# A change to a kernel

A Trainium2 kernel in raw Bass. Each change is traced through the code before it is run; then its result is given, and at the end why.

## The inputs

From the reference program:

~~~python
D_MODEL = 1024
BATCH = 1
SEQ = 512
DEPTH = 1
HEAD_DIM = 64
ATTN_HEADS = 8
ATTN_W = ATTN_HEADS * HEAD_DIM
CONV_W = 256
MEM_HEADS = 4
MEM_W = MEM_HEADS * HEAD_DIM
MIX_W = ATTN_W + CONV_W + MEM_W
N_MEM = 256
DILATED_PATTERNS = ((128, 1), (512, 4), (2048, 16))
ROPE_THETA = 500000.0
ROT_DIM = HEAD_DIM // 4
CONV_K = 31
FFN_CONV_K = 3
D_FF = 2816
IN_COLS = 3 * ATTN_W + 2 * CONV_W + MEM_W
SPLITS = (ATTN_W, 2 * ATTN_W, 3 * ATTN_W, 3 * ATTN_W + 2 * CONV_W)
NORM_EPS = 1e-6
NEG_INF = -1e30
DEPTH_2 = 2
FOX_HEADS = 8
NSA_HEADS = 8
NSA_KV_HEADS = 2
NSA_GROUP = NSA_HEADS // NSA_KV_HEADS
CMP_BLOCK = 32
CMP_STRIDE = 16
CMP_HIDDEN = 4 * HEAD_DIM
SEL_BLOCK = 64
SEL_TOPK = 16
WINDOW = 512
Q_BLOCK = 128
ROPE_DIM = HEAD_DIM // 4
D_FF_2 = 4 * D_MODEL
RMS_EPS = 1e-6
FORGET_BIAS_INIT = 3.0
FORCE_SCORE = 1e6
NEG_BIG = -1e30
FOX_W = FOX_HEADS * HEAD_DIM
NSA_W = NSA_HEADS * HEAD_DIM
KV_W = NSA_KV_HEADS * HEAD_DIM
D_IN = sum(SPLITS_2)
def setup_inputs(seed=0):
    out = dict(first_inputs(seed))
    for name, value in second_inputs(seed + 1).items():
        if name != "x":
            out[name + "_2"] = value
    return out
def setup_inputs(seed=0):
    import zlib
    import numpy as np
    out = dict(_drawn_inputs(seed))
    spreads = {}
    factors = {'mix_norm_g': 6.98,
     'mem_norm_g': 8.0,
     'q_norm_g': 8.0,
     'k_norm_g': 8.0,
     'mq_norm_g': 8.0,
     'mk_norm_g': 8.0,
     'conv_dw_b': 4.167,
     'conv_ln_g': 6.126,
     'conv_ln_b': 7.287,
     'ffn_norm_g': 3.717,
     'ffn_dw_b': 3.722,
     'norm_mix_2': 7.44,
     'b_forget_2': 5.378,
     'cmp_pos_2': 8.0,
     'cmp_b1_2': 8.0,
     'cmp_b2_2': 8.0,
     'norm_mlp_2': 3.831,
     'norm_final_2': 2.867}
    for name, (base, spread) in spreads.items():
        noise = np.random.default_rng([zlib.crc32(name.encode()), seed]).standard_normal(out[name].shape)
        drawn = base * np.exp(spread * noise) if base else spread * noise
        out[name] = __import__('jax').numpy.asarray(drawn.astype(out[name].dtype))
    for name, factor in factors.items():
        out[name] = (out[name] * factor).astype(out[name].dtype)
    return out
~~~

## The kernel

This version passes the check below. Parts that the changes do not touch are left out, as marked.

~~~python
import numpy as np
import concourse.bass as bass
from concourse import mybir
from contextlib import ExitStack
P = 128
S = 512
D = 1024
DC = D // P
HD = 64
NMEM = 256
CONV_K, CONV_W = 31, 256
HALO = CONV_K // 2
# ... lines 13 to 19 left out
RING = 3
B_IN1, B_OUT1, B_UP1, B_DOWN1 = 0, 22, 30, 74
DOWN1_BLOCKS = 3
B_L = B_DOWN1 + DC * DOWN1_BLOCKS
# ... lines 24 to 30 stand in the diff
_PAR = [("mix_g", 8), ("mem_g", 8), ("q_g", 1), ("k_g", 1), ("mq_g", 1), ("mk_g", 1), ("inv_freq", 1),
        ("eps", 1), ("eps64", 1), ("ffn_g", 8), ("conv_w", 2 * CONV_K), ("conv_b", 2), ("ln_g", 2), ("ln_b", 2), ("ffn_w", 44 * 3),
        ("ffn_b", 44), ("norm_final", 8)]
for _l in range(LAYERS):
# ... lines 35 to 41 left out
NPAR = _at
EARLY = PAR["ffn_g"][0]
def build(nc, xT, memT, positions, wstream, params, fconst, bconst, lncount, trig2, out):
# ... lines 45 to 48 left out
    with ctx:
        KIB = 1024
        base = 16512
        def at(name, shape, dtype, offset):
            return nc.alloc_sbuf_tensor_at(name, [P, *shape], dtype, offset=base + offset)
        def sem(name):
            return ctx.enter_context(nc.semaphore(name))
        w_raw = at("w_raw", [RING, 1024], f32, 0)
# ... lines 57 to 59 left out
        hn_hi = at("hn_hi", [DC, S], f32r, 52 * KIB)
        hn_lo = at("hn_lo", [DC, S], f32r, 68 * KIB)
        R = 84 * KIB
        T = R + 88 * KIB
# ... lines 64 to 67 left out
        km = at("km", [2, 2, NMEM], f32, R + 36 * KIB)
        vm = at("vm", [2, 256], f32, R + 40 * KIB)
        conv_in = at("conv_in", [2, S + 2 * HALO], f32, R + 42 * KIB)
        lnr = at("lnr", [S], f32, T + 12 * KIB)
# ... lines 72 to 77 stand in the diff
        srow = at("srow", [2, S], f32, R + 75 * KIB)
        vt1 = at("vt1", [2, S], f32, R + 75 * KIB)
        cos1 = at("cos1", [S], f32, R + 79 * KIB)
        sin1 = at("sin1", [S], f32, R + 81 * KIB)
        mem_x = at("mem_x", [DC, NMEM], f32, R)
        mn_hi = at("mn_hi", [DC, NMEM], f32r, R + 51 * KIB)
        mn_lo = at("mn_lo", [DC, NMEM], f32r, R + 59 * KIB)
        angle = at("angle", [3, S], f32, R + 8 * KIB)
        pos_i = at("pos_i", [S], dt.int32, R + 14 * KIB)
# ... lines 87 to 121 left out
        sq = at("sq", [2, S], f32, T)
        rt = at("rt", [S], f32, T + 4 * KIB)
        ri = at("ri", [S], f32, T + 6 * KIB)
        tmp = at("tmp", [3, S], f32, T + 8 * KIB)
        t1 = at("t1", [S], f32, T + 14 * KIB)
        acc = t1
# ... lines 128 to 135 left out
        Q = T + 16 * KIB
        par = at("par", [NPAR], f32, Q)
        Q += (NPAR * 4 + 31) // 32 * 32
        fc = at("fc", [5 * P + S + 32], f32, Q)
# ... lines 140 to 142 left out
        neg_g = at("neg_g", [2], f32, Q)
# ... lines 144 to 155 left out
        def pcol(name, i=0, n=1):
            a = PAR[name][0] + i
            return par[:, a:a + n]
        ps = [ctx.enter_context(nc.psum_tensor(f"bank{i}", [P, S], f32)) for i in range(8)]
        w_loaded = [sem(f"w_loaded{i}") for i in range(RING)]
        zero_set, w_rounded, w_split, blocks_done = sem("zero_set"), sem("w_rounded"), sem("w_split"), sem("blocks_done")
        x_loaded = [sem(f"x_loaded{n}") for n in range(4)]
        mem_loaded, par_loaded, mask_loaded, pos_loaded, lnc_loaded = (
# ... lines 164 to 170 stand in the diff
        act_took, dve_took, dve_chain, act_chain = (
            sem(n) for n in ("act_took", "dve_took", "dve_chain", "act_chain"))
        qk_sq, qk_sum, qk_var, qk_rt, qk_ri, qk_wide, qk_row, qk_raw, qk_final, rope_sum = (
            sem(n) for n in ("qk_sq", "qk_sum", "qk_var", "qk_rt", "qk_ri", "qk_wide", "qk_row", "qk_raw", "qk_final",
                             "rope_sum"))
        rotated, roped, v_turned, v_kept = sem("rotated"), sem("roped"), sem("v_turned"), sem("v_kept")
        trig_angle, trig_ready = sem("trig_angle"), sem("trig_ready")
        scored, row_min, row_exp, p_turned, p_kept, pv_done, o_kept = (
            sem(n) for n in ("scored", "row_min", "row_exp", "p_turned", "p_kept", "pv_done", "o_kept"))
        conv_taps, ln_sum, ln_centred, ln_sq, ln_rt, ln_full, ln_hi, ln_lo = (
            sem(n) for n in ("conv_taps", "ln_sum", "ln_centred", "ln_sq", "ln_rt", "ln_full", "ln_hi", "ln_lo"))
        o_turned, o_hi, o_lo = sem("o_turned"), sem("o_hi"), sem("o_lo")
        ff_lin, ff_silu, ff_full, ff_sq, ff_hi, ff_lo = (
            sem(n) for n in ("ff_lin", "ff_silu", "ff_full", "ff_sq", "ff_hi", "ff_lo"))
        mix_full, mix_rounded, mix_split = sem("mix_full"), sem("mix_rounded"), sem("mix_split")
        fg_turned, fg_abs, fg_exp, fg_log, fg_cum, fg_parts = (
            sem(n) for n in ("fg_turned", "fg_abs", "fg_exp", "fg_log", "fg_cum", "fg_parts"))
        cmp_full, cmp_out, cmp_biased, cmp_rot, cmp_kept = (
            sem(n) for n in ("cmp_full", "cmp_out", "cmp_biased", "cmp_rot", "cmp_kept"))
        c_scored, c_shift, c_exp, c_prob, c_turned, c_kept, c_pv, c_o = (
            sem(n) for n in ("c_scored", "c_shift", "c_exp", "c_prob", "c_turned", "c_kept", "c_pv", "c_o"))
        trig2_loaded, out_full, out_stored = sem("trig2_loaded"), sem("out_full"), sem("out_stored")
# ... lines 193 to 197 left out
        def tile(kind, i, block, n, bank=None):
# ... lines 199 to 202 left out
        IN1 = []
        for n, (kind, i) in enumerate(IN1_ORDER):
            IN1.append(tile(kind, i, B_IN1 + n, 1, n if n < 4 else (n - 4) % 3))
        QK = {t: e for e, t in enumerate(t for t in IN1 if tiles[t][0] in ("q", "k", "qm", "km"))}
        ROPE = {t: n for n, t in enumerate(t for t in IN1 if tiles[t][0] in ("q", "k"))}
# ... lines 208 to 210 left out
        OUT1 = [tile("add", m, B_OUT1 + m, 1) for m in range(DC)]
        UP1 = [tile(("fg", "fu")[i % 2], i // 2, B_UP1 + i, 1) for i in range(44)]
        DN1 = [tile("add", m, B_DOWN1 + DOWN1_BLOCKS * m, DOWN1_BLOCKS) for m in range(DC)]
# ... lines 214 to 218 left out
        for l in range(LAYERS):
# ... lines 220 to 230 left out
            for half in range(2):
                u = o + UPDOWN + 32 * half
                ph[f"up{half}"] = [tile("relu", i, u + i, 1) for i in range(16)]
                ph[f"down{half}"] = [tile("add", m, u + 16 + 2 * m, 2) for m in range(DC)]
            LIN.append(ph)
        def idx_of_rope(t):
            return tiles[t][1] + (4 if tiles[t][0] == "kr" else 0)
        def filled(t):
            return tiles[t][2] + tiles[t][3]
# ... lines 240 to 246 stand in the diff
            SCALED[t] = len(SCALED) + 1
        NORM_G = {0: "mix_g", 1: "mem_g", 2: "ffn_g", 3: "norm_mix0", 4: "norm_mlp0", 5: "norm_mix1",
                  6: "norm_mlp1", 7: "norm_final"}
        U1 = [("b1", h, t) for h in range(8) for t in range(TT)] + [("mem", h, t) for h in range(4) for t in range(TT)]
        UF = [("fox", h, t) for h in range(8) for t in range(TT)]
        UN = [(k, h, t) for k in ("sel", "win") for h in range(8) for t in range(TT)]
        units, FIRST = list(U1), {"b1": 0}
# ... lines 254 to 259 left out
        def width(u):
            kind, _, t = units[u][:3]
            return S if kind == "b1" else NMEM if kind == "mem" else P * (t + 1)
        def turn_bank(u1, c):
            return (u1 + c) % 3 if c < 3 else c
        LN_AT, TURN_AT = 33, (38, 40, 42, 44)
        LIN_OF = {FIRST["fox", l]: l for l in range(LAYERS)}
        RUNS = [(RING, B_L + TURNS), (B_L + TURNS + 24, B_L + LAYER_BLOCKS + TURNS),
                (B_L + LAYER_BLOCKS + TURNS + 24, NBLOCKS)]
# ... lines 269 to 279 stand in the diff
                    sp.wait_ge(blocks_done, b + (1 - RING))
                else:
                    sp.wait_ge(w_split, b + (1 - RING))
                sp.dma_start(w_raw[:, slot, :], wstream[b]).then_inc(w_loaded[slot], 16)
            for b0, b1 in RUNS:
                with sp.Fori(0, (b1 - b0) // RING) as turn:
                    for j in range(RING):
                        load((b0 + j) % RING, turn * RING + (b0 + j))
# ... lines 288 to 294 left out
        def _(pool):
            def split(slot, loads, b, first=False):
                pool.wait_ge(w_loaded[slot], loads * 16)
                if not first:
                    pool.wait_ge(blocks_done, b + (1 - RING))
                nc.gpsimd.tensor_tensor(w_hi[:, slot, :], w_raw[:, slot, :], zeros,
                                        ALU.add).then_inc(w_rounded, 1)
                pool.wait_ge(w_rounded, b + 1)
                nc.gpsimd.tensor_tensor(w_lo[:, slot, :], w_raw[:, slot, :], w_hi[:, slot, :].bitcast(f32),
                                        ALU.subtract).then_inc(w_split, 1)
# ... lines 305 to 309 left out
            for b0, b1 in RUNS:
# ... lines 311 to 315 left out
                if b1 < NBLOCKS:
                    with pool.Fori(0, 4) as turn:
                        for j in range(6):
                            slot, loads = (b1 + j) % RING, turn * 2 + ((b1 + j) // RING + 1)
                            if j in (0, 2):
                                pool.wait_ge(w_loaded[slot], loads * 16)
# ... lines 322 to 327 left out
        def _(pe):
            last_on_bank = {}
            def linear(t, hi, lo, cols_, chunks, ready=None, first_chunk=0, last=True, base=0, part=None):
                kind, i, block_, n, bank, _, _ = tiles[t]
                c0, c1 = part or (0, chunks)
                if c0 == 0:
                    if bank in last_on_bank:
                        pe.wait_ge(*took(last_on_bank[bank]))
                    last_on_bank[bank] = t
                for c in range(c0, c1):
                    b_, j = block_ + (c + base) // 8, (c + base) % 8
                    if j == 0 or c == 0:
                        pe.wait_ge(w_split, b_ + 1)
                    if ready is not None:
                        pe.wait_ge(ready[0], ready[1] + c + 1)
                    wh, wl = w_hi[:, b_ % RING, j * P:(j + 1) * P], w_lo[:, b_ % RING, j * P:(j + 1) * P]
                    a_h, a_l = hi[:, first_chunk + c, 0:cols_], lo[:, first_chunk + c, 0:cols_]
                    nc.tensor.matmul(ps[bank][:, 0:cols_], wh, a_h, start=c == 0, stop=False)
                    nc.tensor.matmul(ps[bank][:, 0:cols_], wh, a_l, start=False, stop=False)
                    mm = nc.tensor.matmul(ps[bank][:, 0:cols_], wl, a_h, start=False, stop=c == chunks - 1)
                    if last and (j == 7 or c == chunks - 1):
                        mm.then_inc(blocks_done, 1)
            def linear_w1(t, half):
                kind, n, block_, _, bank, _, _ = tiles[t]
                if half == 0:
                    pe.wait_ge(*took(last_on_bank[bank]))
# ... lines 354 to 362 left out
            def norm_mean(n, cols_=S):
                last = (DC - 1) % 2
                for part in range(2):
                    if part == 0:
                        pe.wait_ge(norm_acc, (DC - 2) * (n + 1))
                        if n == 1:
                            pe.wait_ge(rs_kept, 1)
                        elif n == 2:
                            pe.wait_ge(qk_final, len(QK))
                        elif n > 2:
# ... lines 373 to 379 stand in the diff
                mm.then_inc(norm_sum, 1)
            def norm_spread(n, cols_=S):
                pe.wait_ge(norm_ri, max(n, 1))
                for t in range(cols_ // P):
                    col = ri[:, t:t + 1]
# ... lines 385 to 403 left out
            def rotate(n, src, cols_=S):
                if 0 < n <= len(ROPE):
                    pe.wait_ge(rope_sum, n)
                elif n:
                    pe.wait_ge(roped, n - len(ROPE))
                nc.tensor.matmul(ps[5][:, 0:cols_], rot, src, start=True, stop=True).then_inc(rotated, 1)
# ... lines 410 to 413 left out
            def attend(u0, u1, gates_from=None, gate_tiles=()):
                for i in range(u0, u1 + 4):
                    if i < u1:
                        kind, h, t = units[i][:3]
                        bank, w = ps[i % 3], width(i)
                        if kind == "b1":
                            q_, k_ = q1[:, h // 2, t * P:(t + 1) * P], k1[:, h // 2, h % 2, :]
                        elif kind == "mem":
                            q_, k_ = qm[:, h // 2, t * P:(t + 1) * P], km[:, h // 2, h % 2, :]
                        elif kind == "fox":
                            q_, k_ = qa[:, h // 2, t * P:(t + 1) * P], ka[:, h // 2, h % 2, 0:w]
                        else:
# ... lines 426 to 431 stand in the diff
                        if kind == "fox":
                            nc.tensor.matmul(bank[:, 0:w], headsel[0:96, h, :], c3[0:96, 0:w], start=False, stop=False)
                        if not plain:
                            mm = nc.tensor.matmul(bank[:, t * P:w], identb, causal, start=False, stop=True)
# ... lines 436 to 499 left out
            def compressed(u0, n):
                t, step = n // 8, n % 8
                done = TT * LIN_OF[u0] + t
                if step == 1:
                    if t == 0:
                        pe.wait_ge(cmp_kept, 2 * (LIN_OF[u0] + 1))
                        pe.wait_ge(*took(last_on_bank[3]))
# ... lines 507 to 533 left out
            for i in range(len(IN1) + 2):
                if i < len(IN1):
                    t = IN1[i]
                    if tiles[t][0] in ("km", "vm"):
                        linear(t, mn_hi, mn_lo, NMEM, DC, (norm_lo, DC) if tiles[t][:2] == ("km", 0) else None)
# ... lines 539 to 552 stand in the diff
                    w = tokens(t)
                    if t in QK:
                        pe.wait_ge(qk_sq, QK[t] + 1)
                        if QK[t]:
                            pe.wait_ge(qk_var, QK[t])
                        for c in range(w // P):
                            mm = nc.tensor.matmul(ps[4][:, 2 * c:2 * c + 2], sq[:, QK[t] % 2, c * P:(c + 1) * P],
                                                  headmean[:, 0:P:HD], start=True, stop=True)
                        mm.then_inc(qk_sum, 1)
                    if t in ROPE:
                        pe.wait_ge(qk_raw, QK[t] + 1)
                        rotate(ROPE[t], tmp[:, ROPE[t] % 2, :])
                    if t in TURNED:
                        pe.wait_ge(*took(t))
                        if TURNED[t]:
                            pe.wait_ge(v_kept, TURNED[t])
                        turn_tile(vt1[:, TURNED[t] % 2, :], 6, w // P).then_inc(v_turned, 1)
                if 0 <= i - 2 < len(IN1) and IN1[i - 2] in QK:
                    t = IN1[i - 2]
                    e = QK[t]
# ... lines 573 to 583 stand in the diff
            turn_outputs(4, [o1[:, :, c * P:(c + 1) * P] for c in (4, 5)])
            pe.wait_ge(o_lo, 4)
            linear(OUT1[0], mix_hi, mix_lo, S, DC, part=(0, 4))
            pe.wait_ge(ln_lo, 2)
            pe.wait_ge(o_lo, 6)
            linear(OUT1[0], mix_hi, mix_lo, S, DC, part=(4, DC))
            for t in OUT1[1:]:
                linear(t, mix_hi, mix_lo, S, DC)
# ... lines 592 to 597 left out
            for l in range(LAYERS):
                ph = LIN[l]
                jobs = ph["in"]
                for i in range(len(jobs) + 2):
# ... lines 602 to 613 left out
                    if 0 <= i - 1 < len(jobs):
# ... lines 615 to 620 left out
                        if kind == "v":
                            pe.wait_ge(*took(t))
                            pe.wait_ge(v_kept, v_done)
                            turn_tile(sq[:, v_done % 2, :], 6, TT).then_inc(v_turned, 1)
# ... lines 625 to 642 left out
                    if i == 18:
                        pe.wait_ge(cmp_biased, l + 1)
                        pe.wait_ge(roped, roped_n - len(ROPE))
                        nc.tensor.matmul(ps[5][:, 0:2 * NCMP], rot, t1[:, 0:2 * NCMP], start=True,
                                         stop=True).then_inc(cmp_rot, 1)
                    if i == 25:
                        pe.wait_ge(*took(ph["cmp"][3]))
# ... lines 650 to 673 left out
                for half in range(2):
                    up = ph[f"up{half}"]
                    if half == 0:
                        linear_pair(up[0], up[1], (norm_lo, DC * (4 + 2 * l)), 4 + 2 * l)
                    for t in up[2 * (1 - half):]:
                        linear(t, hn_hi, hn_lo, S, DC)
                    for n, t in enumerate(ph[f"down{half}"]):
                        linear(t, hid_hi, hid_lo, S, 16, (ff_lo, 22 + 32 * l + 16 * half) if n == 0 else None)
            norm(7)
        @block.scalar
# ... lines 684 to 708 stand in the diff
                for c in range(DC):
                    act.wait_ge(dve_took, tiles[NORM_AFTER[n][c]][6])
                    if c >= 2:
                        act.wait_ge(norm_acc, (DC - 2) * n + max(c - 2, 1))
                    else:
                        act.wait_ge(norm_sum, n)
                    A(sq[:, c % 2, :], src[:, c, :], ACT.Square).then_inc(norm_sq, 1)
                act.wait_ge(norm_sum, n + 1)
                A(rt[:, 0:TT], ps[7][:, 0:TT], ACT.Sqrt, bias=pcol("eps")).then_inc(norm_rt, 1)
            def norm_ahead(n, ts_):
                for c in range(DC):
                    act.wait_ge(dve_took, tiles[ts_[c]][6])
                    A(hn_hi[:, c, :], x[:, c, :], ACT.Identity, scale=pcol(NORM_G[n], c)).then_inc(norm_hi, 1)
                    if c >= 2:
                        act.wait_ge(norm_acc, (DC - 2) * n + max(c - 2, 1))
                    else:
                        act.wait_ge(norm_sum, n)
                    A(sq[:, c % 2, :], x[:, c, :], ACT.Square).then_inc(norm_sq, 1)
                act.wait_ge(norm_sum, n + 1)
                A(rt[:, 0:TT], ps[7][:, 0:TT], ACT.Sqrt, bias=pcol("eps")).then_inc(norm_rt, 1)
                act.wait_ge(norm_row, n)
                A(rs[:, :], ps[7][:, :], ACT.Copy).then_inc(rs_kept, 1)
            def attend(u0, u1, gates_from=None, gate_tiles=()):
                for i in range(u0, u1 + 2):
# ... lines 733 to 737 left out
                    if g is not None and g >= 0 and (i - gates_from) % 4 == 0:
                        act.wait_ge(*took(gate_tiles[g]))
# ... lines 740 to 751 left out
            def between1(i):
                if i == LN_AT + 2:
                    for c in range(2):
                        act.wait_ge(ln_centred, c + 1)
                        A(sqc[:, c, :], conv_acc[:, c, :], ACT.Square).then_inc(ln_sq, 1)
                if i == LN_AT + 4:
                    act.wait_ge(ln_sum, 2)
                    A(lnr[:, :], ps[3][:, :], ACT.Sqrt, bias=pcol("eps")).then_inc(ln_rt, 1)
# ... lines 760 to 775 left out
                        act.wait_ge(c_pv, done)
                    A(cprobT[:, :], ps[3][:, 0:256], ACT.Copy).then_inc(c_kept, 1)
            def keep_turned(n0, dests, banks):
                for n, d in enumerate(dests):
# ... lines 780 to 793 stand in the diff
                if i < len(IN1):
                    t = IN1[i]
                    kind, idx, _, _, bank = tiles[t][:5]
                    w = tokens(t)
                    if kind == "gg":
                        act.wait_ge(rs_applied, SCALED[t])
                        if idx:
                            act.wait_ge(*took(IN1[0]))
                        A(tmp[:, 2, :], ps[bank][:, :], ACT.Sigmoid).then_inc(act_took, 1)
                    elif t in QK:
                        e = QK[t]
# ... lines 805 to 812 stand in the diff
                                act.wait_ge(rotated, ROPE[t] - 1)
                            A(tmp[:, ROPE[t] % 2, :], ps[bank][:, :], ACT.Identity,
                              scale=neg_g[:, 0:1] if kind == "q" else pcol("k_g")).then_inc(qk_raw, 1)
                        elif kind == "qm":
                            A(qm[:, idx, :], ps[bank][:, :], ACT.Identity, scale=neg_g[:, 1:2]).then_inc(qk_raw, 1)
                        else:
                            g_ = PAR["mk_g"][0]
                            A(km[0:64, idx, 0, :], ps[bank][0:64, 0:w], ACT.Identity, scale=par[0:64, g_:g_ + 1])
                            A(km[64:128, idx, 1, :], ps[bank][64:128, 0:w], ACT.Identity,
                              scale=par[64:128, g_:g_ + 1]).then_inc(qk_raw, 1)
# ... lines 823 to 825 left out
                    elif t in TURNED:
# ... lines 827 to 829 left out
                        A(vt1[:, TURNED[t] % 2, 0:w], ps[bank][:, 0:w], ACT.Copy).then_inc(act_took, 1)
                if 1 <= i:
# ... lines 832 to 834 left out
                    if t in QK:
# ... lines 836 to 843 left out
                        else:
                            act.wait_ge(*took(IN1[2]))
# ... lines 846 to 848 left out
                    if t in TURNED:
                        act.wait_ge(v_turned, TURNED[t] + 1)
                        if TURNED[t] == 0:
                            act.wait_ge(norm_cols, 1)
# ... lines 853 to 885 left out
            for l in range(LAYERS):
# ... lines 887 to 890 left out
                for i in range(len(jobs) + 1):
                    if i < len(jobs):
                        t = jobs[i]
                        kind, idx, _, _, bank = tiles[t][:5]
# ... lines 895 to 945 left out
                for half in range(2):
                    for i, t in enumerate(ph[f"up{half}"]):
                        n = 22 + 32 * l + 16 * half + i
                        act.wait_ge(*took(t))
# ... lines 950 to 952 left out
                        A(sq[:, n % 2, :], tmp[:, n % 3, :], ACT.Square).then_inc(ff_sq, 1)
                        act.wait_ge(ff_sq, n - 21)
                        A(hid_hi[:, i, :], sq[:, n % 2, :], ACT.Copy).then_inc(ff_hi, 1)
# ... lines 956 to 961 left out
        def _(dve):
            V = nc.vector
            chain = [0]
            def link(ins):
                chain[0] += 1
                ins.then_inc(dve_chain, 1)
                dve.wait_ge(dve_chain, chain[0])
            def norm_add(n, c, cols_=S):
# ... lines 970 to 977 stand in the diff
            def scale(t):
                dve.wait_ge(blocks_done, filled(t))
                bank = ps[tiles[t][4]]
                V.tensor_tensor(bank[:, :], bank[:, :], rs[:, :], ALU.mult).then_inc(rs_applied, 1)
            def norm(n, src):
                norm_inverse(n)
# ... lines 984 to 987 left out
            def norm_low(n, src, hi, lo):
                for c in range(DC):
                    dve.wait_ge(norm_hi, DC * n + c + 1)
                    V.scalar_tensor_tensor(out=lo[:, c, :], in0=src[:, c, :], scalar=pcol(NORM_G[n], c),
                                           in1=hi[:, c, :].bitcast(f32), op0=ALU.mult, op1=ALU.subtract).then_inc(norm_lo, 1)
            def norm_columns(n, cols_=S):
                a, b = (0, TT) if n == 0 else (TT, TT + cols_ // P)
                dve.wait_ge(norm_rt, n + 1)
                V.tensor_scalar(cols[:, 3, a:b], ps[7][:, 0:b - a], EPS, EPS, ALU.add, ALU.mult)
                V.reciprocal(cols[:, 2, a:b], rt[:, 0:b - a]).then_inc(norm_cols, 1)
            taps = [0]
            def conv_tap():
                n = taps[0]
                if n == 2 * CONV_K:
                    return
                taps[0] += 1
                c, k = n // CONV_K, n % CONV_K
                src, w = conv_in[:, c, k:k + S], pcol("conv_w", c * CONV_K + k)
# ... lines 1006 to 1012 stand in the diff
                    ins = V.scalar_tensor_tensor(out=conv_acc[:, 0, :] if c == 0 and k == CONV_K - 1 else run, in0=src,
                                                 scalar=w, in1=run, op0=ALU.mult, op1=ALU.add)
                ins.then_inc(conv_taps, 1)
            def between1(i):
                if i < LN_AT:
                    conv_tap()
                if i == LN_AT + 1:
                    dve.wait_ge(ln_sum, 1)
                    for c in range(2):
                        V.tensor_tensor(conv_acc[:, c, :], conv_acc[:, c, :], ps[3][:, :], ALU.subtract).then_inc(ln_centred, 1)
# ... lines 1023 to 1028 left out
                if i - 1 in TURN_AT:
                    c = TURN_AT.index(i - 1)
                    dve.wait_ge(o_hi, c + 1)
                    V.tensor_tensor(mix_lo[:, c, :], ps[3][:, :], mix_hi[:, c, :].bitcast(f32),
                                    ALU.subtract).then_inc(o_lo, 1)
            def compressed(u0, n):
                t, step = n // 8, n % 8
                done = TT * LIN_OF[u0] + t
                if step == 1:
# ... lines 1038 to 1042 left out
                    V.tensor_tensor(crow[:, 0:8 * NCMP].rearrange("p (h n) -> p h n", h=8), sc, mnb,
                                    ALU.subtract).then_inc(c_shift, 1)
# ... lines 1045 to 1104 left out
            def keep_turned(n0, pairs, banks):
                for n, (hi, lo) in enumerate(pairs):
                    dve.wait_ge(o_hi, n0 + n + 1)
                    V.tensor_tensor(lo, ps[banks[n]][:, :], hi.bitcast(f32), ALU.subtract).then_inc(o_lo, 1)
            def add_residual(ts_, n=None):
                for m, t in enumerate(ts_):
                    dve.wait_ge(blocks_done, filled(t))
                    V.tensor_tensor(x[:, m, :], ps[tiles[t][4]][:, :], x[:, m, :], ALU.add).then_inc(dve_took, 1)
                    if n is not None and 2 <= m < DC - 1:
                        norm_add(n, m - 1)
                    if n is not None and n < 7:
                        dve.wait_ge(norm_hi, DC * n + m + 1)
                        V.scalar_tensor_tensor(out=hn_lo[:, m, :], in0=x[:, m, :], scalar=pcol(NORM_G[n], m),
                                               in1=hn_hi[:, m, :].bitcast(f32), op0=ALU.mult,
                                               op1=ALU.subtract).then_inc(norm_lo, 1)
# ... lines 1120 to 1125 stand in the diff
            TWO_PI = 2 * np.pi
            C1 = 6.28125
            C2 = float(np.float32(np.round((TWO_PI - C1) * 2 ** 21) / 2 ** 21))
            C3 = TWO_PI - C1 - C2
            MAGIC = 12582912.0
            PI = 3.1415925
            ang, turns, red = (angle[:, i, :] for i in range(3))
            link(V.tensor_copy(pos_f[:, :], pos_i[:, :]))
            link(V.tensor_scalar(ang, pos_f[:, :], pcol("inv_freq"), None, ALU.mult))
            link(V.tensor_scalar(turns, ang, 1.0 / TWO_PI, MAGIC, ALU.mult, ALU.add))
# ... lines 1136 to 1153 stand in the diff
            V.memset(km[0:64, :, 1, :], 0.0)
            dve.wait_ge(rs_kept, 1)
            for i in range(len(IN1) + 2):
                if i == 3:
                    dve.wait_ge(mem_loaded, 16)
                    norm_low(1, mem_x, mn_hi, mn_lo)
                    for c in range(1, DC - 1):
                        norm_add(1, c, NMEM)
                if i == 4:
# ... lines 1163 to 1169 stand in the diff
                    scale(IN1[i - 1])
                    scale(IN1[i])
                    dve.wait_ge(*took(IN1[i]))
                    dve.wait_ge(rs_applied, SCALED[IN1[i]])
                    V.tensor_tensor(conv_in[:, c, HALO:HALO + S], ps[tiles[IN1[i - 1]][4]][:, :], tmp[:, 2, :],
                                    ALU.mult).then_inc(dve_took, 1)
# ... lines 1176 to 1181 stand in the diff
                    dve.wait_ge(qk_sum, e + 1)
                    if e >= 2:
                        dve.wait_ge(qk_wide, e - 1)
                    V.tensor_tensor(cols[:, 0, half].rearrange("p (t h) -> p t h", h=2),
                                    ps[4][:, 0:n8].rearrange("p (t h) -> p t h", h=2),
                                    bass.AP(extra.tensor, extra.offset, [extra.ap[0], [1, n8 // 2], [0, 2]]),
                                    ALU.add).then_inc(qk_var, 1)
# ... lines 1189 to 1192 left out
                                                scalar=64.0 if kind in ("q", "qm") else 1.0, in1=cols[:, 1, half],
                                                op0=ALU.mult, op1=ALU.mult))
                    link(V.scalar_tensor_tensor(out=cols[:, 0, tall], in0=cols[:, 0, tall], scalar=-0.5,
# ... lines 1196 to 1213 stand in the diff
                    e, w = QK[t], tokens(t)
                    dve.wait_ge(qk_row, e + 1)
                    if t in ROPE:
                        n = ROPE[t]
                        part = (t1, ri)[n % 2]
                        dve.wait_ge(rope_sum, n + 1)
                        if kind == "q":
                            V.tensor_tensor(q1[:, idx, :], ps[7][:, :], part[:, :], ALU.mult).then_inc(qk_final, 1)
                        else:
                            V.tensor_tensor(k1[0:64, idx, 0, :], ps[7][0:64, :], part[0:64, :], ALU.mult)
                            V.tensor_tensor(k1[64:128, idx, 1, :], ps[7][64:128, :], part[64:128, :],
                                            ALU.mult).then_inc(qk_final, 1)
                    elif kind == "qm":
                        dve.wait_ge(qk_raw, e + 1)
                        V.tensor_tensor(qm[:, idx, :], ps[7][:, :], qm[:, idx, :], ALU.mult).then_inc(qk_final, 1)
                    else:
                        dve.wait_ge(qk_raw, e + 1)
# ... lines 1231 to 1236 stand in the diff
                dve.wait_ge(ln_hi, c + 1)
                V.tensor_tensor(mix_lo[:, 4 + c, :], lny[:, c, :], mix_hi[:, 4 + c, :].bitcast(f32),
                                ALU.subtract).then_inc(ln_lo, 1)
            keep_turned(4, [(mix_hi[:, c, :], mix_lo[:, c, :]) for c in (6, 7)], (4, 5))
            add_residual(OUT1, 2)
            norm_inverse(2)
            dve.wait_ge(rs_kept, 2)
            for j in range(22 + 1):
                for k in range(2):
# ... lines 1246 to 1248 left out
                    if p_ >= 0 and k == 0:
                        dve.wait_ge(*took(UP1[2 * p_ + 1]))
# ... lines 1251 to 1253 left out
                    if p_ >= 0 and k == 1:
                        dve.wait_ge(ff_full, p_ + 1)
                        dve.wait_ge(ff_hi, p_ + 1)
                        V.tensor_tensor(hid1_lo[:, p_, :], tmp[:, p_ % 3, :], hid1_hi[:, p_, :].bitcast(f32),
                                        ALU.subtract).then_inc(ff_lo, 1)
                    if j < 22:
# ... lines 1260 to 1264 left out
                        V.scalar_tensor_tensor(out=y[:, 0:S - 1], in0=src[:, 1:S], scalar=pcol("ffn_w", 3 * ch + 2),
                                               in1=y[:, 0:S - 1], op0=ALU.mult, op1=ALU.add).then_inc(dve_took, 1)
            add_residual(DN1, 3)
            roped_n, turned = len(ROPE), 6
            for l in range(LAYERS):
# ... lines 1270 to 1284 left out
                for i in range(len(jobs) + 2):
# ... lines 1286 to 1347 left out
                    if 0 <= i - 2 < len(jobs) and tiles[jobs[i - 2]][0] in ("qr", "kr"):
                        t = jobs[i - 2]
                        kind, idx, _, _, bank = tiles[t][:5]
# ... lines 1351 to 1432 left out
    at = {"ga": (glu, 0, 256), "gg": (glu, 128, 256), "q": (w, 0, P), "k": (w, 512, P), "v": (w, 1024, P),
          "qm": (w, 2048, P), "km": (kvm, 0, P), "vm": (kvm, 256, P)}
    out = []
    for kind, n in IN1_ORDER:
# ... lines 1437 to 1463 left out
def _params(i):
    f = np.float32
    par = np.zeros((P, NPAR), f)
    def put(name, a):
        at, w = PAR[name]
# ... lines 1469 to 1506 left out
def _constants():
# ... lines 1508 to 1519 left out
    fconst = np.concatenate([np.eye(P, dtype=f), rot, headmean, np.full((P, P), 1 / D, f),
# ... lines 1521 to 1527 left out
        for part in (0, 32, 64):
# ... lines 1529 to 1541 left out
def kernel(**inputs):
# ... lines 1543 to 1545 left out
    fconst, bconst, lnc, trig2 = _constants()
# ... lines 1547 to 1559 left out
~~~

## The check

Each version is built for the chip and then run in the instruction-level simulator with its race detector on. The run must end, and the outputs must be finite and agree with the reference within bounds. A version can fail by a data race, a semaphore race, a deadlock, NaN or inf, wrong values, a read of memory that it has not written, or a refusal by the build. The simulator fills memory that was never written with NaN and refuses most reads of bytes that still belong to an earlier tile.

## Change 1, to the kernel above

~~~diff
--- before.py
+++ after.py
@@ -24,7 +24,7 @@
 IN1_ORDER = [("ga", 0), ("gg", 0), ("ga", 1), ("gg", 1), ("v", 0), ("q", 0), ("k", 0), ("v", 1), ("q", 1), ("k", 1),
              ("km", 0), ("q", 2), ("k", 2), ("km", 1), ("q", 3), ("k", 3), ("vm", 0), ("qm", 0), ("v", 2), ("qm", 1),
              ("vm", 1), ("v", 3)]
-IN1_TAPS = [0] * 4 + [2] * 18 + [0]
+IN1_TAPS = {5: 4, 8: 3, 11: 3, 14: 3, 17: 5, 18: 3, 19: 5, 20: 3, 21: 4}
 IN2, TURNS, GATES, BOTH, OUT2, UPDOWN = 0, 7, 31, 47, 55, 63
 LAYER_BLOCKS = UPDOWN + 64
 NBLOCKS = B_L + LAYERS * LAYER_BLOCKS
@@ -72,6 +72,8 @@
         lni = at("lni", [S], f32, T + 14 * KIB)
         sqc = at("sqc", [2, S], f32, R + 63 * KIB)
         lny = at("lny", [2, S], f32, R + 83 * KIB)
+        sqm = at("sqm", [2, NMEM], f32, R + 83 * KIB)
+        accm = at("accm", [NMEM], f32, R + 85 * KIB)
         conv_acc = at("conv_acc", [2, S], f32, R + 47 * KIB)
         o1 = at("o1", [TT, 768], f32, R + 51 * KIB)
         lnc = at("lnc", [TT, S], f32, R + 67 * KIB)
@@ -164,7 +166,7 @@
             sem(n) for n in ("mem_loaded", "par_loaded", "mask_loaded", "pos_loaded", "lnc_loaded"))
         norm_sq, norm_sum, norm_rt, norm_hi, norm_lo = (
             sem(n) for n in ("norm_sq", "norm_sum", "norm_rt", "norm_hi", "norm_lo"))
-        par_early, norm_cols = sem("par_early"), sem("norm_cols")
+        par_early, fc_loaded, norm_cols = sem("par_early"), sem("fc_loaded"), sem("norm_cols")
         norm_acc, norm_ri, norm_row = sem("norm_acc"), sem("norm_ri"), sem("norm_row")
         csc_kept, trig_scaled = sem("csc_kept"), sem("trig_scaled")
         rs_kept, rs_applied, rope_in, gated = sem("rs_kept"), sem("rs_applied"), sem("rope_in"), sem("gated")
@@ -240,7 +242,7 @@
         def took(t):
             return (act_took if tiles[t][5] == "act" else dve_took), tiles[t][6]
         def first_sq(c):
-            return sq[:, 0, :] if c == 0 else sq[:, 1, :] if c == DC - 1 else ps[4 + c % 2][:, :]
+            return sq[:, 0, :] if c == 0 else sq[:, 1, :] if c == DC - 1 else ps[6 + c % 2][:, :]
         NORM_AFTER = {2: OUT1, 3: DN1, 4: LIN[0]["out"], 5: LIN[0]["down1"], 6: LIN[1]["out"], 7: LIN[1]["down1"]}
         SCALED = {}
         for t in IN1[0:4] + UP1 + [t for ph in LIN for t in ph["in"] if tiles[t][0] in ("gate", "kz", "cmp", "v")]:
@@ -269,11 +271,11 @@
         block = ctx.enter_context(nc.Block())
         @block.sync
         def _(sp):
-            for n, s in ((None, 0), (0, None), (1, None), (None, 1), (2, None), (3, None), (None, 2)):
-                if s is None:
-                    sp.dma_start(x[:, 2 * n:2 * n + 2, :], xT[:, 2 * n:2 * n + 2, :]).then_inc(x_loaded[n], 16)
-                else:
-                    sp.dma_start(w_raw[:, s, :], wstream[s]).then_inc(w_loaded[s], 16)
+            sp.dma_start(w_raw[:, 0, :], wstream[0]).then_inc(w_loaded[0], 16)
+            for n in range(4):
+                sp.dma_start(x[:, 2 * n:2 * n + 2, :], xT[:, 2 * n:2 * n + 2, :]).then_inc(x_loaded[n], 16)
+            for s in range(1, RING):
+                sp.dma_start(w_raw[:, s, :], wstream[s]).then_inc(w_loaded[s], 16)
             sp.dma_start(mem_x[:, :, :], memT).then_inc(mem_loaded, 16)
             def load(slot, b, unsplit_before=False):
                 if unsplit_before:
@@ -373,7 +375,7 @@
                             pe.wait_ge(rs_kept, n - 1)
                     else:
                         pe.wait_ge(norm_sq, DC * (n + 1))
-                    src = sq[:, last, :] if part else acc[:, :]
+                    src = (sq if n != 1 else sqm)[:, last, :] if part else (acc if n != 1 else accm)[:, :]
                     for t in range(cols_ // P):
                         mm = nc.tensor.matmul(ps[7][:, t:t + 1], src[:, t * P:(t + 1) * P], mean1024[:, 0:1],
                                               start=part == t == 0, stop=part == 1 and t == cols_ // P - 1)
@@ -426,6 +428,8 @@
                             q_ = qb[:, h % 4, t * P:(t + 1) * P]
                             k_ = ksw[:, 0 if kind == "sel" else 1, h // 4, 0:w]
                         plain = kind in ("b1", "mem")
+                        if units[i] == ("mem", 0, 0):
+                            pe.wait_ge(qk_final, len(QK))
                         if i - u0 < 3 and gates_from is not None:
                             pe.wait_ge(*took(last_on_bank[i % 3]))
                         mm = nc.tensor.matmul(bank[:, 0:w], q_, k_, start=True, stop=plain)
@@ -539,14 +543,15 @@
                     elif i == 0:
                         linear(t, hn_hi, hn_lo, S, DC, (norm_lo, 0))
                     elif i == 2:
-                        linear(t, hn_hi, hn_lo, S, DC, part=(0, 4))
-                        pe.wait_ge(par_loaded, 32)
+                        linear(t, hn_hi, hn_lo, S, DC, part=(0, 2))
+                        pe.wait_ge(fc_loaded, 16)
                         norm_mean(0)
-                        linear(t, hn_hi, hn_lo, S, DC, part=(4, DC))
+                        linear(t, hn_hi, hn_lo, S, DC, part=(2, 6))
                         norm_spread(0)
+                        linear(t, hn_hi, hn_lo, S, DC, part=(6, DC))
                     else:
                         linear(t, hn_hi, hn_lo, S, DC)
-                        if i == 4:
+                        if i == 6:
                             norm_mean(1, NMEM)
                 if 0 <= i - 1 < len(IN1):
                     t = IN1[i - 1]
@@ -573,11 +578,13 @@
                     pe.wait_ge(qk_wide, e + 1)
                     if e:
                         pe.wait_ge(qk_final, e)
+                    else:
+                        pe.wait_ge(norm_cols, 2)
                     turn_tile(tmp[:, 2, :], 7, tokens(t) // P).then_inc(qk_row, 1)
             for bank in range(3):
                 pe.wait_ge(*took(last_on_bank[bank]))
             pe.wait_ge(v_kept, len(TURNED))
-            pe.wait_ge(qk_final, len(QK))
+            pe.wait_ge(qk_final, QK[IN1[15]] + 1)
             attend(0, len(U1))
             pe.wait_ge(p_kept, len(U1))
             pe.wait_ge(o_kept, len(U1))
@@ -684,25 +691,22 @@
         def _(act):
             A = nc.scalar.activation
             act.dma_start(par[:, 0:EARLY], params[:, 0:EARLY]).then_inc(par_early, 16)
-            act.dma_start(pos_i[:, :], positions.to_broadcast([P, S])).then_inc(pos_loaded, 16)
-            act.dma_start(fc[:, :], fconst).then_inc(par_loaded, 16)
-            act.dma_start(par[:, EARLY:], params[:, EARLY:]).then_inc(par_loaded, 16)
-            def norm_first(n, src, hi, cols_=S):
+            act.dma_start(fc[:, :], fconst).then_inc(fc_loaded, 16)
+            def norm_first(n, src, hi):
                 for c in range(DC):
                     if n == 0 and c % 2 == 0:
                         act.wait_ge(x_loaded[c // 2], 16)
                     if n == 0 and c == 0:
                         act.wait_ge(par_early, 16)
                     A(hi[:, c, :], src[:, c, :], ACT.Identity, scale=pcol(NORM_G[n], c)).then_inc(norm_hi, 1)
+            def norm_first_squares(n, src):
                 for c in range(DC):
                     if n == 0 and c >= 3:
                         act.wait_ge(norm_acc, c - 2)
                     elif n and c >= 2:
                         act.wait_ge(norm_acc, (DC - 2) * n + max(c - 2, 1))
-                    elif n:
-                        act.wait_ge(norm_sum, n)
-                    d = first_sq(c) if n == 0 else sq[:, c % 2, 0:cols_]
-                    A(d, src[:, c, :], ACT.Square).then_inc(norm_sq, 1)
+                    A(first_sq(c) if n == 0 else sqm[:, c % 2, :], src[:, c, :], ACT.Square).then_inc(norm_sq, 1)
+            def norm_first_root(n, cols_=S):
                 act.wait_ge(norm_sum, n + 1)
                 A(rt[:, 0:cols_ // P], ps[7][:, 0:cols_ // P], ACT.Sqrt, bias=pcol("eps")).then_inc(norm_rt, 1)
             def norm(n, src):
@@ -780,14 +784,22 @@
                     act.wait_ge(o_turned, n0 + n + 1)
                     A(d, ps[banks[n]][:, :], ACT.Copy).then_inc(o_hi, 1)
             norm_first(0, x, hn_hi)
+            act.dma_start(pos_i[:, :], positions.to_broadcast([P, S])).then_inc(pos_loaded, 16)
+            act.dma_start(par[:, EARLY:], params[:, EARLY:]).then_inc(par_loaded, 16)
+            norm_first_squares(0, x)
+            norm_first_root(0)
             act.wait_ge(norm_row, 1)
             A(rs[:, :], ps[7][:, :], ACT.Copy).then_inc(rs_kept, 1)
             act.dma_start(lnc[:, :, :], lncount).then_inc(lnc_loaded, 16)
             act.dma_start(bc[:, :], bconst).then_inc(mask_loaded, 16)
-            act.wait_ge(mem_loaded, 16)
             for i in range(len(IN1) + 1):
-                if i == 3:
-                    norm_first(1, mem_x, mn_hi, NMEM)
+                if i == 2:
+                    act.wait_ge(mem_loaded, 16)
+                    norm_first(1, mem_x, mn_hi)
+                    norm_first_squares(1, mem_x)
+                if i == 6:
+                    norm_first_root(1, NMEM)
+                if i == 4:
                     act.wait_ge(trig_angle, 1)
                     A(sin1[:, :], angle[:, 0, :], ACT.Sin).then_inc(trig_ready, 1)
                     A(cos1[:, :], angle[:, 1, :], ACT.Sin).then_inc(trig_ready, 1)
@@ -805,8 +817,6 @@
                         act.wait_ge(blocks_done, filled(t))
                         if e >= 2:
                             act.wait_ge(qk_sum, e - 1)
-                        else:
-                            act.wait_ge(norm_sum, 2)
                         A(sq[:, e % 2, 0:w], ps[bank][:, 0:w], ACT.Square).then_inc(qk_sq, 1)
                         if t in ROPE:
                             if ROPE[t] >= 2:
@@ -970,8 +980,9 @@
                 dve.wait_ge(norm_sq, DC * n + c + 1)
                 if c > 1:
                     dve.wait_ge(norm_acc, (DC - 2) * n + c - 1)
-                V.tensor_tensor(acc[:, 0:cols_], sq[:, 0, 0:cols_] if c == 1 else acc[:, 0:cols_],
-                                first_sq(c) if n == 0 else sq[:, c % 2, 0:cols_], ALU.add).then_inc(norm_acc, 1)
+                run, q_ = (accm, sqm) if n == 1 else (acc, sq)
+                V.tensor_tensor(run[:, 0:cols_], q_[:, 0, 0:cols_] if c == 1 else run[:, 0:cols_],
+                                first_sq(c) if n == 0 else q_[:, c % 2, 0:cols_], ALU.add).then_inc(norm_acc, 1)
             def norm_inverse(n, cols_=S):
                 dve.wait_ge(norm_rt, n + 1)
                 V.reciprocal(ri[:, 0:cols_ // P], rt[:, 0:cols_ // P]).then_inc(norm_ri, 1)
@@ -1006,7 +1017,7 @@
                 run = ps[3][:, :] if c == 0 else conv_acc[:, 1, :]
                 if k == 0:
                     dve.wait_ge(*took(IN1[2 * c]))
-                    dve.wait_ge(par_loaded, 32)
+                    dve.wait_ge(par_loaded, 16)
                     ins = V.tensor_scalar(run, src, w, pcol("conv_b", c), ALU.mult, ALU.add)
                 else:
                     dve.wait_ge(conv_taps, n)
@@ -1120,6 +1131,19 @@
                     if n is not None and m == DC - 1:
                         norm_add(n, m - 1)
             dve.wait_ge(par_early, 16)
+            for c in range(DC):
+                gx = ps[4 + c % 2][:, :]
+                if c % 2 == 0:
+                    dve.wait_ge(x_loaded[c // 2], 16)
+                if c >= 2:
+                    dve.wait_ge(norm_lo, c - 1)
+                link(V.tensor_scalar(gx, x[:, c, :], pcol("mix_g", c), None, ALU.mult))
+                dve.wait_ge(norm_hi, c + 1)
+                V.tensor_tensor(hn_lo[:, c, :], gx, hn_hi[:, c, :].bitcast(f32), ALU.subtract).then_inc(norm_lo, 1)
+            for c in range(1, DC - 1):
+                norm_add(0, c)
+            norm_columns(0)
+            norm_inverse(0)
             dve.wait_ge(pos_loaded, 16)
             V.tensor_scalar(neg_g[:, 0:1], pcol("q_g"), -1.0, None, ALU.mult)
             V.tensor_scalar(neg_g[:, 1:2], pcol("mq_g"), -1.0, None, ALU.mult)
@@ -1136,18 +1160,11 @@
             link(V.tensor_scalar(turns, turns, -MAGIC, None, ALU.add))
             for c_ in (C1, C2, C3):
                 link(V.scalar_tensor_tensor(out=ang, in0=turns, scalar=-c_, in1=ang, op0=ALU.mult, op1=ALU.add))
-            for n in range(4):
-                dve.wait_ge(x_loaded[n], 16)
-            norm_low(0, x, hn_hi, hn_lo)
-            for c in range(1, DC - 1):
-                norm_add(0, c)
             link(V.tensor_scalar(turns, ang, np.pi / 2, None, ALU.add))
             link(V.tensor_scalar(red, turns, PI, -TWO_PI, ALU.is_gt, ALU.mult))
             link(V.tensor_tensor(turns, turns, red, ALU.add))
             link(V.tensor_scalar(turns, turns, PI, -PI, ALU.min, ALU.max))
             V.tensor_scalar(ang, ang, PI, -PI, ALU.min, ALU.max).then_inc(trig_angle, 1)
-            norm_columns(0)
-            norm_inverse(0)
             V.memset(conv_in[:, :, 0:HALO], 0.0)
             V.memset(conv_in[:, :, HALO + S:], 0.0)
             V.memset(km[64:128, :, 0, :], 0.0)
@@ -1163,7 +1180,7 @@
                     dve.wait_ge(trig_ready, 2)
                     V.memset(k1[64:128, :, 0, :], 0.0)
                     link(V.memset(k1[0:64, :, 1, :], 0.0))
-                if i == 5:
+                if i == 7:
                     norm_columns(1, NMEM)
                 if i < len(IN1) and tiles[IN1[i]][0] == "gg":
                     c = tiles[IN1[i]][1]
@@ -1176,6 +1193,16 @@
                 if 0 <= i - 1 < len(IN1) and IN1[i - 1] in QK:
                     t = IN1[i - 1]
                     kind, idx, _, _, bank = tiles[t][:5]
+                    if t in ROPE:
+                        n = ROPE[t]
+                        part = (t1, ri)[n % 2]
+                        dve.wait_ge(rotated, n + 1)
+                        V.scalar_tensor_tensor(out=part[:, :], in0=ps[bank][:, :],
+                                               scalar=neg_g[:, 0:1] if kind == "q" else pcol("k_g"), in1=cos1[:, :],
+                                               op0=ALU.mult, op1=ALU.mult).then_inc(dve_took, 1)
+                        link(V.tensor_tensor(ps[5][:, :], ps[5][:, :], sin1[:, :], ALU.mult))
+                        dve.wait_ge(*took(t))
+                        V.tensor_tensor(part[:, :], ps[5][:, :], part[:, :], ALU.add).then_inc(rope_sum, 1)
                     e, n8 = QK[t], 2 * tokens(t) // P
                     half = slice(8 * (e % 2), 8 * (e % 2) + n8)
                     extra = cols[:, 3, TT:TT + 2] if kind == "km" else cols[:, 3, 0:TT]
@@ -1196,18 +1223,6 @@
                                                 in1=cols[:, 1, half], op0=ALU.mult, op1=ALU.mult))
                     V.scalar_tensor_tensor(out=cols[:, 1, half], in0=cols[:, 0, tall], scalar=1.5, in1=cols[:, 1, half],
                                            op0=ALU.add, op1=ALU.mult).then_inc(qk_ri, 1)
-                    if t in ROPE:
-                        n = ROPE[t]
-                        part = (t1, ri)[n % 2]
-                        dve.wait_ge(rotated, n + 1)
-                        V.scalar_tensor_tensor(out=part[:, :], in0=ps[bank][:, :],
-                                               scalar=neg_g[:, 0:1] if kind == "q" else pcol("k_g"), in1=cos1[:, :],
-                                               op0=ALU.mult, op1=ALU.mult).then_inc(dve_took, 1)
-                        link(V.tensor_tensor(ps[5][:, :], ps[5][:, :], sin1[:, :], ALU.mult))
-                        dve.wait_ge(*took(t))
-                        V.tensor_tensor(part[:, :], ps[5][:, :], part[:, :], ALU.add).then_inc(rope_sum, 1)
-                for _ in range(IN1_TAPS[i] if i < len(IN1_TAPS) else 0):
-                    conv_tap()
                 if 0 <= i - 2 < len(IN1) and IN1[i - 2] in QK:
                     t = IN1[i - 2]
                     kind, idx = tiles[t][:2]
@@ -1231,6 +1246,8 @@
                         V.tensor_tensor(km[0:64, idx, 0, :], ps[7][0:64, 0:w], km[0:64, idx, 0, :], ALU.mult)
                         V.tensor_tensor(km[64:128, idx, 1, :], ps[7][64:128, 0:w], km[64:128, idx, 1, :],
                                         ALU.mult).then_inc(qk_final, 1)
+                for _ in range(IN1_TAPS.get(i, 0)):
+                    conv_tap()
             dve.wait_ge(lnc_loaded, 16)
             attend(0, len(U1))
             for c in range(2):
~~~

### Trace

1. Hunks in order.
 - IN1_TAPS becomes a dict.
 - `sqm` (2 KiB, R+83) and `accm` (1 KiB, R+85) are added.
 - `fc_loaded` is split from `par_loaded`.
 - `first_sq` moves from banks 4/5 to 6/7.
 - The sp load order changes.
 - `norm_mean` takes sqm/accm for n=1.
 - PE waits for `qk_final` at ("mem",0,0).
 - IN1 tile 2 is cut into parts 2/6/8, and `norm_mean(1)` moves to i==6.
 - A `norm_cols` 2 wait comes before the first turn into bank 7, and attend starts at `QK[IN1[15]] + 1`.
 - ACT's `norm_first` is split in three and its DMAs move. The memory norm goes to i==2 and i==6, trig to i==4, and the norm_sum 2 wait goes.
 - `norm_add` takes accm/sqm, and the tap waits for par_loaded 16.
 - DVE's first norm moves ahead of trig and uses gx in banks 4/5. `norm_columns(1)` moves to i==7, rope goes before the row statistics, and taps go after the finals.

2. DMA counts. fc alone raises fc_loaded to 16, and `par[:, EARLY:]` alone raises par_loaded to 16. The printed waits are `fc_loaded, 16` and `par_loaded, 16`. Do ACT and DVE read fc too early? PE waits for fc before it raises norm_sum to 1, ACT waits for norm_sum 1, and DVE waits for norm_rt 1, so later reads are covered. `eps`, `mix_g` and `mem_g` lie below EARLY.

3. gx. c=0 uses bank 4 and c=1 bank 5; c=2 reuses bank 4 after norm_lo >= 1, and c=7 reuses bank 5 after norm_lo >= 6. `link` orders the write before the subtract. Each subtract has one PSUM input, and the fp32 write is legal. `x_loaded[c // 2]` and norm_hi c+1 are waited for. PE first writes banks 4 and 5 after linear(0), which needs norm_lo 8.

4. First squares. ACT writes c=1 to bank 7, c=2 to bank 6, c=3 to bank 7 after norm_acc 1, c=4 to bank 6 after norm_acc 2, and c=6 to bank 6 after norm_acc 4. While DVE reads c, ACT can write only c+1, in the other bank. Could mean(0) overwrite bank 7 early? It waits for norm_acc 6, when c=1..6 are consumed; c=7 lives in `sq[:, 1, :]`. The collision suspicion closes there.

5. First-norm cycle. PE: linear(0), linear(1), part (0,2), mean (needs fc, norm_acc 6, norm_sq 8). ACT: root after norm_sum 1. DVE: columns, then inverse raising norm_ri to 1. PE: part (2,6), spread, part (6,8). ACT: rs, rs_kept 1. DVE reaches its norm without any PE wait and its trig without blocking. No cycle. The cut accumulation in bank 2 has other matmuls only in another bank between its parts.

6. Memory norm. ACT i=2 gives norm_hi 16 and squares c=0, 1 into fresh sqm. c=2 and c=3 need norm_acc 7; c=4 needs 8, when add c=2 has read slot 0; c=7 needs 11. DVE does these adds at i=3. Can DVE get there? Its i=1 needs gg0 from ACT, which is issued before ACT's i=2. ACT's gg1 comes after the squares, and DVE's adds precede `scale(IN1[2])`. No cycle. The last square is `sqm[:, 1, :]`, matching `last` = 1. sqm begins where sin1 ends (R+83), and accm ends at R+86, inside R; among printed buffers only lny overlaps, written later.

7. Trig. ACT i=4 waits for trig_angle 1, which DVE raises before its loop. DVE i=4 waits for trig_ready 2, and DVE is blocked on nothing from ACT beyond gg1 at i=3. neg_g is written before trig_angle, so ACT's q scale at i=5 is ordered. Placement of pos_f is left out.

8. norm_mean(1) at PE i=6: norm_acc 12 and norm_sq 16 are already produced; bank 7 is free through rs_kept 1. ACT i=6 takes the root on norm_sum 2 before tile 6. PE's linear(6) needs, for bank 2, only IN1[2] taken (DVE i=3). DVE i=7 waits for norm_rt 2. Bank 7 is next written at PE i=7, tile 5, e=0: `pe.wait_ge(norm_cols, 2)` holds it until DVE's reciprocal, after the read of bank 7 on the strict FIFO DVE queue. DVE i=6 needs PE's i=6 rotate and qk_sum, not the turn. It closes. km statistics need `cols[:, 3, TT:]` only at i=11. Whether ACT's qk root uses rt is in omitted lines.

9. Removed norm_sum 2 wait. It protected sq from mean(1), which now reads sqm. The mean(0) read of sq is covered by norm_sum 1. t1, the part of rope 0, is acc, but mean(1) reads accm.

10. Rope earlier. DVE waits for rotated n+1; PE rotates after qk_raw, so ACT has finished both reads of the tile's bank. Tile order of dve_took is kept. Part reuse: n=2 is written at i=9, and n=0 was consumed at i=7; n=3 at i=10, n=1 at i=8. rotate(n) waits for rope_sum n, given in DVE's preceding rope stage. PE's statistics for e wait for qk_var e, from an earlier DVE trip. No cycle.

11. Taps. Running sums: 4, 7, 10, 13 (i=14), 18, 21, 26, 29, 33 (i=21). Tap number 31, which reads bank 3 last and writes conv_acc 0, falls at i=21. The remaining 29 run in between1 for i=0..28, before LN_AT = 33. Tap 0 at i=5 follows both gg tiles, so bank 3 is free.

12. Early attention. QK tiles are 5,6,8,9,10,11,12,13,14,15,17,19; QK[IN1[15]] = 9, wait 10. All q1 and k1 finals are within 10. qm 0 and qm 1 are 11 and 12, and the first mem unit waits for 12. Could PE overwrite bank 7 while DVE finalises qm 1 at i=21, or bank 3 before tap 31? Scores use `ps[i % 3]`, whose last tiles are awaited. The semaphore names and `row_min` indicate that turning P follows exp, which follows DVE's attend, placed after the whole IN1 loop including finals and taps. The waits themselves are in omitted lines; printed uses of bank 3 in this phase start at LN_AT + 1, after the taps.

13. The sp order only permutes distinct buffers and semaphores. The moved pos_i DMA writes R+14..16, apart from mem_x and angle.

14. No failure follows from the printed lines. The riskiest new access is the first turn into bank 7 against the memory norm's readers, closed by `pe.wait_ge(norm_cols, 2)`; next is attention starting before the qm finals, closed by DVE's program order and the mem unit's wait. Forecast: it passes, with leftover risk in hidden aliases and hidden attend waits.

Verdict before the run: it passes the check (chance of passing: 82 in 100).

### Result

The version passed the check.

## Why change 1 passed

A near version deadlocked:

~~~text
DeadlockException: Deadlock detected!
simulate(): machine quiescent with 15 timeline(s) still parked — deadlock:
  Core 0: ACT waits for DVE, DVE waits for ACT.
  The program has branches, so an instruction said to be still to come may never run.
  Core 0: ACT is stuck at I-12647 (EventSemaphore, just before kernel.py:815): rs_applied (Sem130) is 2 and must be >= 4. DVE I-15062 (TensorTensor, kernel.py:993) would add 1, but comes 11 instructions after I-15045, where DVE is stuck; 71 more instructions would add to it.
[cut]
~~~

From that version to this one:

~~~diff
--- before.py
+++ after.py
@@ -797,5 +797,4 @@
                     act.wait_ge(mem_loaded, 16)
                     norm_first(1, mem_x, mn_hi)
-                if i == 4:
                     norm_first_squares(1, mem_x)
                 if i == 6:
~~~

The riskiest change is the split memory norm, where ACT and DVE feed each other. At i == 3 DVE runs `norm_add(1, c, NMEM)`, whose first wait is `norm_sq` >= 10, before `scale(IN1[2])` and `scale(IN1[3])`. ACT's gg 1 at its own i == 3 needs `act.wait_ge(rs_applied, SCALED[t])`, value 4. So ACT must issue the squares before gg 1. `norm_first_squares(1, mem_x)` under `if i == 2:` does that: squares 2 to 7 need `norm_acc` 7 to 11, which DVE's adds supply without anything from gg 1.

The near version has `if i == 4:` before that call. ACT then meets gg 1 first. Its message shows ACT at `rs_applied` 2 against 4, and the DVE TensorTensor that would add 1 lying 11 instructions past I-15045, where DVE is stuck. The message does not print DVE's wait; it is likely `norm_sq` >= 10 in the first add, since `norm_hi` 16 was already issued at i == 2. The rule comes from the code's waits plus the in-order ACT and VectorE queues, which the Trainium skill's TensorE page calls strict FIFO.

Bank 7 is separately held by `pe.wait_ge(norm_cols, 2)`, and sq is safe because the memory norm has its own `sqm` and `accm`; removing either was not run.

On a chip. No chip run of this version is shown, and a pass in the simulator leaves that open.

The trace in hindsight. The forecast was right. Step 6 decided it: it placed the squares at ACT i=2 and DVE's adds before `scale(IN1[2])`, which is the cycle the near version closes. It also noted that ACT's gg1 comes after the squares, though not that moving them past it would deadlock. Step 5 is false in "its trig without blocking": DVE first waits for `norm_rt` 1, which needs PE's mean, and for `pos_loaded`. Its conclusion of no cycle stands.

Step 7's "DVE is blocked on nothing from ACT beyond gg1 at i=3" holds only if "beyond" means later in ACT's order: in that trip DVE also waits for `norm_hi` up to 16 and `norm_sq` up to 15, both from ACT's i == 2 block. Its conclusion stands, since that block precedes ACT's i == 4.

Step 12 rested on semaphore names for the hidden attend waits, and steps 7 and 8 left pos_f and the qk root to omitted lines. The pass settles these for the checker only.

To carry over. When a producer block is moved to another trip of an unrolled pipeline, list what the consumer engine does after its wait on that block, and check that nothing the producer's queue meets before the block needs it.
